# A change to a kernel

A Trainium2 kernel in raw Bass. Each change is traced through the code before it is run; then its result is given, and at the end why.

## The inputs

From the reference program:

~~~python
D_MODEL = 1024
BATCH = 1
SEQ = 256
DEPTH = 2
N_HEADS = 16
N_KV_HEADS = 4
HEAD_DIM = D_MODEL // N_HEADS
GROUP = N_HEADS // N_KV_HEADS
QKV_DIM = (N_HEADS + 2 * N_KV_HEADS) * HEAD_DIM
ROT_DIM = HEAD_DIM // 4
ROPE_THETA = 500000.0
MOBA_BLOCK = 256
MOBA_TOPK = 3
MOBA_QCHUNK = 16
SWA_WINDOW = 128
D_FF = 3584
N_EXPERTS = 8
TOP_K = 2
PLE_DIM = 256
LN_EPS = 1e-5
N_EVEN = (DEPTH + 1) // 2
N_ODD = DEPTH // 2
DN_HEADS = 4
DN_HEAD_DIM = 128
DN_WIDTH = DN_HEADS * DN_HEAD_DIM
DN_CONV = 4
DN_CHUNK = 64
SWA_HEADS = 8
SWA_HEAD_DIM = 64
SWA_WIDTH = SWA_HEADS * SWA_HEAD_DIM
DILATED_CONFIGS = ((128, 1), (512, 4), (2048, 16))
ATTN_BLOCK = 128
ROPE_DIM = SWA_HEAD_DIM // 4
D_MIX = DN_WIDTH + SWA_WIDTH
IN_SPLITS = (3 * DN_WIDTH, DN_WIDTH, DN_HEADS, DN_HEADS, SWA_WIDTH, SWA_WIDTH, SWA_WIDTH)
IN_WIDTH = sum(IN_SPLITS)
D_FF_2 = 2816
FFN_CONV = 3
NORM_EPS = 1e-6
_drawn_inputs = setup_inputs
def setup_inputs(seed=0):
    out = dict(first_inputs(seed))
    for name, value in second_inputs(seed + 1).items():
        if name != "x":
            out[name + "_2"] = value
    return out
def setup_inputs(seed=0):
    import zlib
    import numpy as np
    out = dict(_drawn_inputs(seed))
    spreads = {}
    factors = {'sinks': 5.671, 'post_ffn_norm_2': 3.32}
    for name, (base, spread) in spreads.items():
        noise = np.random.default_rng([zlib.crc32(name.encode()), seed]).standard_normal(out[name].shape)
        drawn = base * np.exp(spread * noise) if base else spread * noise
        out[name] = __import__('jax').numpy.asarray(drawn.astype(out[name].dtype))
    for name, factor in factors.items():
        out[name] = (out[name] * factor).astype(out[name].dtype)
    return out
~~~

## The kernel

This version passes the check below. Parts that the changes do not touch are left out, as marked.

~~~python
from contextlib import ExitStack
import numpy as np
import concourse.bass as bass
from concourse import mybir
F32R = mybir.dt.float32r
F32 = mybir.dt.float32
I32 = mybir.dt.int32
ALU = mybir.AluOpType
ACT = mybir.ActivationFunctionType
AXX = mybir.AxisListType.X
P = 128
S = 256
NT = S // P
DM = 1024
KC = DM // P
NHEAD = 16
DH = 64
# ... lines 18 to 28 left out
DN_H = 4
# ... lines 30 to 56 left out
def constants():
    p = np.arange(P)[:, None]
    f = np.arange(P)[None, :]
    parts = {}
# ... lines 61 to 78 left out
    at, cols, n = {}, [], 0
    for name, a in parts.items():
        a = np.asarray(a, dtype=np.float32)
        at[name] = (n, a.shape[1])
        n += a.shape[1]
        cols.append(a)
    return np.ascontiguousarray(np.concatenate(cols, axis=1)), at
# ... lines 86 to 92 left out
    def new(self, name, step=1):
# ... lines 94 to 110 left out
        self.ev, self.name, self.step, self.n = events, events.tag + name, step, 0
# ... lines 112 to 115 left out
    def mark(self, *key):
        self.n += self.step or 1
        if self.ev.marked is not None:
            self.ev.marked[self] = self.ev.marked.get(self, 0) + (self.step or 1)
            self.ev.plan.in_loop.add((self.name, key))
        self.ev.plan.value[self.name, key] = self.n
        return self.sem, self.step
    def at(self, *key):
        value = self.ev.plan.value
        v = value[self.name, key] if self.ev.plan.counted else value.get((self.name, key), 1)
        if self.counts:
            self.ev.seen = max(self.ev.seen, v + (self.ev.turn is None and (self.name, key) in self.ev.plan.in_loop)
                               * (NE - 1) * self.ev.plan.per.get(self.name, 0))
        if self.ev.turn is not None:
            return self.sem, v + self._turns()
        if (self.name, key) in self.ev.plan.in_loop:
            v += (NE - 1) * self.ev.plan.per.get(self.name, 0)
        return self.sem, v
# ... lines 134 to 147 left out
    def mark(self, *key):
        use = 1
        for before, n in self.ev.plan.opens.get(self.name, ()):
            if before < self.ev.seen:
                use = max(use, n)
        self.ev.plan.value[self.name, key] = use
        if self.ev.marked is not None:
            self.ev.plan.in_loop.add((self.name, key))
        return self.sem, 1
def build_program(nc, A, plan, debug=None):
    cst_np, cst_at = constants()
    NC = cst_np.shape[1]
    with ExitStack() as ctx:
# ... lines 161 to 166 left out
        X = sb("X", [P, NT, DM])
        R = sb("R", [P, NT, DM])
        xT = [sb(f"xT_{part}", [P, KC, S], F32R) for part in ("hi", "lo")]
        aT = [sb(f"aT_{part}", [P, KC, S], F32R) for part in ("hi", "lo")]
# ... lines 171 to 195 left out
        qk2 = vec
# ... lines 197 to 230 left out
        bank = [ctx.enter_context(nc.psum_tensor(f"bank{b}", [P, 512], F32)) for b in range(8)]
        def C(name, a=0, b=None):
            at, n = cst_at[name]
            return cst[:, at + a:at + (n if b is None else b)]
# ... lines 235 to 250 left out
        st6, mv, sd, rstd = sm(NT, 2, 6), sm(NT, 2), sm(NT), sm(NT)
        ss = sm(NT, DN_H)
# ... lines 253 to 259 left out
        tick = sm(9)
        spare = sm(1)
        ba, beta, sp1, sp2, gl = sm(NT, 8), sm(NT, DN_H), sm(NT, DN_H), sm(NT, DN_H), sm(NT, DN_H)
# ... lines 263 to 265 left out
        alog, dtb = sm(2, DN_H), sm(2, DN_H)
# ... lines 267 to 284 left out
            E.groups = Groups(ev, "groups", 1)
# ... lines 286 to 293 left out
        M = events("")
# ... lines 295 to 298 left out
        x_ready = ev.new("x_ready")
# ... lines 300 to 309 left out
        stats, rooted, prenorm, hidden = ev.new("stats"), ev.new("rooted"), ev.new("prenorm"), ev.new("hidden")
# ... lines 311 to 324 left out
        def stream_order():
            for L in range(4):
# ... lines 327 to 334 left out
                else:
                    n = FFN_STEPS[L]
                    gu, dw, pre = ("wu_ffn_gu", "wu_ffn_d", ()) if L == 0 else ("wu_up", "wu_down", (L - 2,))
# ... lines 338 to 347 left out
        def expert_order():
            def gu(f):
# ... lines 350 to 363 left out
        for key, arr, idx in stream_order():
# ... lines 365 to 372 left out
        after = expert_base + NE * TURN
# ... lines 374 to 387 left out
        def index(key, base=None):
            return unit_at[key] if base is None else base + order.index(key)
        order = [k for k, _, _ in EXPERT]
        def unit(E, pe, key, base=None):
# ... lines 392 to 412 left out
        def ahead(E, split, eng, key, base=None):
# ... lines 414 to 469 left out
                                sem, v = M.lo.at("unit", expert_base + (j - RAW) % TURN)
# ... lines 471 to 493 left out
        def _(gp):
# ... lines 495 to 577 left out
            for L in (2, 3):
# ... lines 579 to 583 left out
                if L == 2:
                    load_mask(3)
                    gp.wait_ge(*x_ready.at(2, "ffn", 1))
                    load_layer(3)
            if debug:
                k = 0
                for L, w in debug["dump"]:
                    gp.wait_ge(*x_ready.at(L, w, 1))
                    gp.dma_start(A["dbg"][k].rearrange("(t p) d -> p t d", p=P), X[:, :, :]).then_inc(*stored.mark("dbg", k))
                    k += 1
        @block.tensor
        def _(pe):
            def open_bank(E, b):
                before, n = E.free[b].opened(E.groups)
                if before:
                    pe.wait_ge(E.free[b].sem, n)
                return bank[b]
            def turn_tile(stage, t, ready, scaled=False):
                pe.wait_ge(*ready(t))
                for g in range(2):
                    o = open_bank(M, turn_bank(stage, t, g))
                    for c in range(4):
                        dst, src = o[:, c * P:(c + 1) * P], X[:, t, (4 * g + c) * P:(4 * g + c + 1) * P]
                        if scaled:
                            mm = nc.tensor.matmul(dst, src, diag[:, t, :], start=True, stop=True)
# ... lines 609 to 616 stand in the diff
                        pe.wait_ge(*xs_ready.at(stage, t, g))
            def keep_warm(n, b):
# ... lines 619 to 627 left out
            def part(name, L, units, n, lhs, b0, i, t):
# ... lines 629 to 631 left out
                for kc in range(4 * i, 4 * i + 4):
                    mm = mm3(o[:, :], [a[:, kc, t * P:(t + 1) * P] for a in lhs],
                             [w[:, (kc % 4) * 512:(kc % 4 + 1) * 512] for w in u], kc == 0, kc == KC - 1)
                last = (name, L, n, t) if i else ("unit",) + key
                if i or t:
# ... lines 637 to 644 stand in the diff
                            for kc in range(4 * i, 4 * i + 4):
                                c0 = (kc % 4) * 512 + cols(half, m)
                                mm = mm3(o[half][:, m * S:(m + 1) * S], [w[:, c0:c0 + P] for w in u],
                                         [a[:, kc, :] for a in xT], kc == 0 and m == 0, kc == KC - 1, lone=False)
                        if i == 1:
                            mm.then_inc(*M.groups.mark(*names_b[half]))
                    if i == 0:
                        mm.then_inc(*M.groups.mark(*name_a))
                        released(M, unit_at[key], *name_a)
                    else:
                        released(M, unit_at[key], *names_b[1])
# ... lines 656 to 682 left out
            def turn_heads(L, key, srcs, ready, banks):
                for t in range(NT):
                    pe.wait_ge(*ready(t))
# ... lines 686 to 695 left out
            def mixer(L):
# ... lines 697 to 700 left out
                def block(n, b0):
                    for i in range(2):
                        for t in range(NT):
# ... lines 704 to 717 stand in the diff
                block(1, 0)
                turn_heads(L, 0, queries(0), lambda t: roped.at(L, t, 0), 6)
# ... lines 720 to 743 left out
            def local_attention(L):
# ... lines 745 to 751 left out
                for i in range(7):
# ... lines 753 to 758 left out
                    if i >= 4 and i < 6:
                        if i == 4:
                            for t in range(NT):
                                pe.wait_ge(*M.free[2 + t].at("oT", L, t))
                        part("wo", L, "wo", 0, aT, 0, 0, i - 4)
                out_ready(L, range(4))
                out_projection(L)
            def dense_ffn(L):
                n = FFN_STEPS[L]
# ... lines 768 to 774 stand in the diff
                    for t in tiles:
                        for nb in range(2):
# ... lines 777 to 794 left out
                        down(s, (t,))
            def router():
# ... lines 797 to 802 stand in the diff
                o = open_bank(M, 1)
                for t in range(NT):
# ... lines 805 to 808 left out
                nc.tensor.matmul(o[:, 0:NE], C("before"), memb[:, 0, :], start=True, stop=True)
                nc.tensor.matmul(o[:, NE:2 * NE], ones, memb[:, 0, :], start=True, stop=False)
                nc.tensor.matmul(o[:, NE:2 * NE], C("before"), memb[:, 1, :], start=False, stop=True)
# ... lines 812 to 883 left out
            def delta(L):
                def heads(o, name, t, pair):
                    for h in range(DN_H):
                        mm = pair(o[:, h * P:(h + 1) * P], h)
                    mm.then_inc(*M.groups.mark(name, L, t))
                def product(lhs, rhs):
                    return lambda dst, h: nc.tensor.matmul(dst, lhs(h), rhs(h), start=True, stop=True)
                def turn_feature(c0, t):
                    return lambda dst, h: nc.tensor.transpose(dst, dn["cv"][:, c0 + h, t * P:(t + 1) * P], ident)
# ... lines 893 to 899 left out
                def project(nb, b0, units=range(2)):
# ... lines 901 to 906 stand in the diff
                    nc.tensor.matmul(o[0:16, 0:S], wba_s[:, L - 2, kc, :], xT[0][:, kc, :], start=(kc == 0), stop=False,
                                     skip_group_check=True)
# ... lines 909 to 924 stand in the diff
                pe.wait_ge(*squares.at(L, "k"))
# ... lines 926 to 928 left out
                for t in range(NT):
                    mm = nc.tensor.matmul(o[:, t * DN_H:(t + 1) * DN_H], C("upto"), gl[:, t, :], start=True, stop=True)
# ... lines 931 to 944 left out
                for t in range(NT):
                    heads(open_bank(M, t), "kn", t, turn_feature(DN_H, t))
                for t in range(NT):
                    pe.wait_ge(*M.free[2 + t].at("brow", L, t))
                    heads(open_bank(M, 2 + t), "kk", t, product(lambda h: dn["cv"][:, DN_H + h, t * P:(t + 1) * P],
# ... lines 950 to 958 stand in the diff
                for n in range(LEVELS):
                    for t in range(NT):
                        pe.wait_ge(*inverse.at(L, n, "LT", t))
                        if n == 1:
                            pe.wait_ge(*M.free[t].at("lv", L, 0, "X", t))
# ... lines 964 to 966 left out
                        for h in range(DN_H):
# ... lines 968 to 970 left out
                            else:
# ... lines 972 to 977 stand in the diff
                        part("in", L, "in", filler[0], xT, 6, filler[1], 0)
                    for t in range(NT):
                        pe.wait_ge(*M.free[t].at("lv", L, n, "X", t))
# ... lines 981 to 995 left out
                for t in range(NT):
                    pe.wait_ge(*M.free[t].at("kn", L, t))
                    pe.wait_ge(*M.free[6 + t].at("vn", L, t))
# ... lines 999 to 1035 left out
            def turn_outputs(L):
                for t in range(NT):
# ... lines 1038 to 1041 left out
                    mm.then_inc(*M.groups.mark("oT", L, t))
# ... lines 1043 to 1054 left out
            def embedding_gate(L):
                stage = (L, "ffn")
                def ready(t):
                    return x_ready.at(L, "ffn", t)
                def gate(nb, i, t):
                    part("pg", L, "pg", nb, xT, 2 * nb, i, t)
# ... lines 1061 to 1072 stand in the diff
                gate(1, 0, 1)
                if L == 0:
                    turn_tile((1, "in"), 0, lambda t: x_ready.at(0, "ple", t))
                gate(1, 1, 1)
            for L in range(2):
# ... lines 1078 to 1080 left out
                    pe.wait_ge(*xs_ready.at("first"))
                mixer(L)
# ... lines 1083 to 1090 stand in the diff
                    router()
                    gather(M, "moe", "first")
# ... lines 1093 to 1108 left out
            for L in range(2, 4):
                def enter(which, warm):
                    for t in range(NT):
# ... lines 1112 to 1119 stand in the diff
                enter("mix", WARM_RMS)
                dense_ffn(L)
        @block.scalar
        def _(ac):
            def wait_self(E=M):
                ac.wait_ge(*E.act.last())
            def walk(*key):
                ahead(M, split_hi, ac, key)
            def copy_T(stage, L, t):
                for g in range(2):
                    b = turn_bank(stage, t, g)
                    if L < 2:
                        ac.wait_ge(*M.groups.at("tx", stage, t, g))
                        src = bank[b][:, :].rearrange("p (c n) -> p c n", n=P)
                    else:
                        ac.wait_ge(*M.free[b].at("xT", stage, t, g))
                        src = turned_in[:, 2 * t + g, :, :]
                    nc.scalar.copy(xT[0][:, 4 * g:4 * g + 4, t * P:(t + 1) * P], src) \
                        .then_inc(*M.act.mark("xT", stage, t, g))
            def block_out(name, L, n, b0, dst, scale=1.0):
                for t in range(NT):
                    ac.wait_ge(*M.groups.at(name, L, n, t))
                    nc.scalar.activation(dst[:, t, :], bank[b0 + t][:, :], ACT.Copy, scale=scale) \
                        .then_inc(*M.free[b0 + t].mark(name, L, n, t))
# ... lines 1144 to 1163 left out
            def turned(L, p):
                for e in range(2):
                    ac.wait_ge(*M.groups.at("pt", L, 2 * p + e))
                    if p and e == 0:
                        ac.wait_ge(*M.groups.at("pv", L, p - 1))
                    nc.scalar.copy(att["pt"][:, e, :], bank[6 + e][:, 0:384]).then_inc(*M.free[6 + e].mark("pt", L, 2 * p + e))
            def heads_out(L, p, out0):
                ac.wait_ge(*M.groups.at("pv", L, p))
                nc.scalar.copy(aT[0][:, out0 + p, :], bank[2 + p % 2][:, 0:S]).then_inc(*M.act.mark("aT", L, p))
            def mixer(L):
# ... lines 1174 to 1185 left out
                walk("qkv", L, 3)
                exps(L, 0)
# ... lines 1188 to 1199 stand in the diff
                for t in range(NT):
                    ac.wait_ge(*M.groups.at("oT", L, t))
# ... lines 1202 to 1213 stand in the diff
                ac.wait_ge(*stats.at(L, which, t))
# ... lines 1215 to 1225 stand in the diff
                wait_self()
                for name, th, nb, b, key in halves:
                    if th == t:
                        ac.wait_ge(*M.groups.at(name, L, *key))
                        nc.scalar.activation(junk[:, t, nb * 512:(nb + 1) * 512], bank[b][:, :], ACT.Square,
                                             accum_out=ss[:, t, nb:nb + 1]).then_inc(*M.act.mark("sq", L, which, nb, t))
                root(L, which, t, ss[:, t, 0:1], 1.0 / DM, C("rms_eps"))
            def dense_act(L):
                n = FFN_STEPS[L]
                for s in range(n):
                    b = 4 + 2 * (s % 2)
                    walk("gu", L, s, 0)
                    if L == 0:
                        ac.wait_ge(*M.groups.at("gu", L, s, 0))
# ... lines 1240 to 1249 left out
                    for half, buf in enumerate((ffn["cbg"], ffn["cbv"])):
                        ac.wait_ge(*M.groups.at("gu", L, s, half))
# ... lines 1252 to 1255 left out
                        ins.then_inc(*M.act.mark("tap", L, s, half))
# ... lines 1257 to 1270 left out
            def experts(E, tag, base):
                def walk(*key):
                    ahead(E, split_hi, ac, key, base)
# ... lines 1274 to 1277 left out
                def silu(f):
# ... lines 1279 to 1287 left out
                def turned(f):
                    ac.wait_ge(*E.groups.at(tag, "tr", f))
                    if f >= 2:
                        ac.wait_ge(*E.groups.at(tag, "dn", f - 2))
                    nc.scalar.copy(hTe[0][:, f % 2, :], bank[2 + f % 2][:, :]).then_inc(*E.act.mark(tag, "hTe", f))
# ... lines 1293 to 1309 left out
            def delta(L):
                def tap(j, b):
                    ac.wait_ge(*M.groups.at("cv", L, j))
                    for m in range(2):
                        ins = nc.scalar.activation(dn["cv"][:, 2 * j + m, :], bank[b][:, m * S:(m + 1) * S], ACT.Identity,
                                                   scale=cw[:, L - 2, 2 * j + m, 3:4])
                    ins.then_inc(*M.act.mark("tap", L, j))
                def silu(j, b):
                    ac.wait_ge(*M.free[b].at("cv", L, j))
                    v = dn["cv"][:, 2 * j:2 * j + 2, :].rearrange("p a b -> p (a b)")
                    nc.scalar.activation(v, v, ACT.Silu).then_inc(*M.act.mark("silu", L, j))
                def square(name, dst, j0):
# ... lines 1322 to 1337 stand in the diff
                square("k", dn["sqk"], 2)
                walk("in", L, 0)
                tap(0, 2)
                tap(1, 3)
                ac.wait_ge(*M.groups.at("ssk", L))
                nc.scalar.activation(ssk.rearrange("p a b -> p (a b)"), bank[6][:, 0:N_DN], ACT.Sqrt, bias=C("rms_eps")) \
# ... lines 1344 to 1349 left out
                nc.scalar.activation(expg, ngc, ACT.Exp, scale=-1.0).then_inc(*M.act.mark("expg", L))
                ac.wait_ge(*decay.at(L, "last"))
                nc.scalar.activation(kdsc, kdsc, ACT.Exp).then_inc(*M.act.mark("kdsc", L))
# ... lines 1353 to 1368 left out
                block_out("in", L, 3, 4, dn["z"])
# ... lines 1370 to 1372 left out
                    nc.scalar.activation(dn["z"][:, t, :], dn["z"][:, t, :], ACT.Silu).then_inc(*M.act.mark("zs", L, t))
# ... lines 1374 to 1388 stand in the diff
                nc.scalar.copy(dn["u"][:, 0:DN_H, :].rearrange("p a b -> p (a b)"), bank[0][:, :]).then_inc(*M.free[0].mark("u", L, 0))
# ... lines 1390 to 1395 left out
                for t in range(NT):
                    ac.wait_ge(*(M.free[4].at("o0", L) if t == 0 else M.free[7].at("o1", L)))
                    for h in range(DN_H):
                        ins = nc.scalar.activation(dn["AT"][:, t * DN_H + h, :], dn["o"][:, t * DN_H + h, :], ACT.Square, accum_out=ss[:, t, h:h + 1])
# ... lines 1400 to 1405 stand in the diff
            M.ev.seen = V.ev.seen = 0
# ... lines 1407 to 1416 left out
            for L in range(2):
# ... lines 1418 to 1439 left out
                else:
# ... lines 1441 to 1446 left out
                    for t in range(NT):
                        ac.wait_ge(*x_ready.at(L, "mix", t))
# ... lines 1449 to 1451 left out
                    nc.scalar.activation(w2, w2, ACT.Exp).then_inc(*M.act.mark("w2"))
# ... lines 1453 to 1483 left out
                sigmoid(1, 0)
# ... lines 1485 to 1496 stand in the diff
                for t in range(NT):
# ... lines 1498 to 1523 left out
        def _(ve):
# ... lines 1525 to 1527 left out
            def step(ins, E=M, *key):
                ins.then_inc(*E.dve.mark(*key))
# ... lines 1530 to 1532 left out
            def walk(*key):
                ahead(M, split_lo, ve, key)
            def rest_T(stage, L, t):
                for g in range(2):
# ... lines 1537 to 1539 left out
                    cols = slice(t * P, (t + 1) * P)
# ... lines 1541 to 1548 left out
            def vec_row(v):
                s = v % VSLOTS
                ve.wait_ge(vecs[s].sem, 16 * (v // VSLOTS + 1))
                return vec[:, s, :]
# ... lines 1553 to 1575 left out
            def scores(L, p):
# ... lines 1577 to 1587 left out
                if L == 1:
# ... lines 1589 to 1592 left out
                    ins = V_.tensor_tensor(esink[:, i, :, :], nmax[:, i, :, :], sinks[:, 2 * p:2 * p + 2].unsqueeze(2).to_broadcast(two), ALU.add)
                    ins.then_inc(*maxed.mark(p))
            def normalise(L, p):
# ... lines 1596 to 1600 left out
                for q, (a, c) in enumerate(((0, P), (P, 3 * P))):
                    pr = att["pr"][:, i, :, a:c]
                    ins = V_.tensor_tensor(pr, pr, rden[:, i, :, q:q + 1].to_broadcast([P, 2, c - a]), ALU.mult)
                ins.then_inc(*probs.mark(L, p))
            def heads_rest(L, p, out0):
                ve.wait_ge(*M.groups.at("pv", L, p))
                ve.wait_ge(*M.act.at("aT", L, p))
                V_.tensor_tensor(aT[1][:, out0 + p, :], bank[2 + p % 2][:, 0:S], aT[0][:, out0 + p, :].bitcast(F32), ALU.subtract) \
                    .then_inc(*M.free[2 + p % 2].mark("pv", L, p))
            def mixer(L):
# ... lines 1611 to 1622 left out
                for i in range(2, 12):
                    if i < 8:
                        scores(L, i)
                    if i < 9:
                        normalise(L, i - 1)
# ... lines 1628 to 1642 stand in the diff
                        heads_rest(L, i - 4, 4)
            def norm_tile(L, which, v, t, take):
                for nb in range(2):
                    take(t, nb)
                    step(V_.bn_stats(st6[:, t, nb, :], R[:, t, nb * 512:(nb + 1) * 512]))
                sync()
                V_.bn_aggr(mv[:, t, :], st6[:, t, :, :].rearrange("p a b -> p (a b)")).then_inc(*stats.mark(L, which, t))
                ve.wait_ge(*stats.at(L, which, t))
                g, b = vec_row(v), vec_row(v + 1)
                ins = V_.scalar_tensor_tensor(R[:, t, :], R[:, t, :], mv[:, t, 0:1], g, ALU.subtract, ALU.mult)
# ... lines 1653 to 1658 left out
                chain(V_.reciprocal(rstd[:, t:t + 1], sd[:, t:t + 1]))
                V_.scalar_tensor_tensor(X[:, t, :], R[:, t, :], rstd[:, t:t + 1], b, ALU.mult, ALU.add) \
# ... lines 1661 to 1679 stand in the diff
                chain(V_.reciprocal(rstd[:, t:t + 1], sd[:, t:t + 1]))
                V_.tensor_scalar(diag[:, t, :], ident, rstd[:, t:t + 1], None, ALU.mult).then_inc(*prenorm.mark(L, which, t))
# ... lines 1682 to 1690 left out
            def dense_dve(L):
                n = FFN_STEPS[L]
                for s in range(n):
                    b = 4 + 2 * (s % 2)
                    walk("gu", L, s, 0)
                    if L == 0:
                        ve.wait_ge(*M.free[b].at("sg", L, s))
                        ve.wait_ge(*M.groups.at("gu", L, s, 1))
# ... lines 1699 to 1707 left out
                    for half, buf in enumerate((ffn["cbg"], ffn["cbv"])):
                        ve.wait_ge(*M.groups.at("gu", L, s, half))
                        ve.wait_ge(*M.act.at("tap", L, s, half))
# ... lines 1711 to 1716 left out
                        for m in range(2):
                            c = half * 22 + 2 * s + m
                            ins = V_.scalar_tensor_tensor(buf[:, s % 2, m, 2:S], o[:, m * S:m * S + S - 2], fcw[:, c, 0:1],
# ... lines 1720 to 1798 left out
                def walk(*key):
                    ahead(E, split_lo, ve, key, base)
# ... lines 1801 to 1838 left out
            def delta(L):
                def conv(j, b):
                    ve.wait_ge(*M.groups.at("cv", L, j))
                    ve.wait_ge(*M.act.at("tap", L, j))
                    for tap in (2, 1, 0):
                        d = 3 - tap
                        for m in range(2):
                            c = 2 * j + m
                            ins = V_.scalar_tensor_tensor(dn["cv"][:, c, d:S], bank[b][:, m * S:m * S + S - d],
                                                          cw[:, L - 2, c, tap:tap + 1], dn["cv"][:, c, d:S], ALU.mult, ALU.add)
                            if tap or not m:
                                step(ins)
                        if tap:
                            sync()
                    ins.then_inc(*M.free[b].mark("cv", L, j))
# ... lines 1854 to 1859 stand in the diff
                chain(V_.tensor_tensor(sp1, ba[:, :, DN_H:8], dtb[:, L - 2:L - 1, :].to_broadcast([P, NT, DN_H]), ALU.add))
# ... lines 1861 to 1868 stand in the diff
                V_.scalar_tensor_tensor(gl, sp2, -1.0, gl, ALU.mult, ALU.mult).then_inc(*decay.mark(L, "g"))
# ... lines 1870 to 1877 stand in the diff
                sync()
# ... lines 1879 to 1884 left out
                for t in range(NT):
                    ve.wait_ge(*M.groups.at("grow", L, t))
                    gr = bank[4 + t][:, :].rearrange("p (h n) -> p h n", n=P)
                    if t == 0:
                        V_.tensor_tensor(kdsc, gr[:, :, P - 1], ngc[:, 0, :], ALU.add).then_inc(*decay.mark(L, "last"))
# ... lines 1890 to 1903 left out
                ve.wait_ge(*M.act.at("silu", L, 3))
# ... lines 1905 to 1927 left out
                def token_values():
                    for t in range(NT):
                        ve.wait_ge(*M.groups.at("vn", L, t))
# ... lines 1931 to 1933 left out
                        ins.then_inc(*M.free[6 + t].mark("vn", L, t))
                half = [slice(t * DN_H, (t + 1) * DN_H) for t in range(NT)]
                def level_block(n, t):
                    if n:
                        ve.wait_ge(*M.groups.at("lv", L, n - 1, "X", t))
                    V_.tensor_tensor(dn["LT"][:, half[t], :], dn["AT"][:, half[t], :],
                                     msk[:, n * P:(n + 1) * P].unsqueeze(1).to_broadcast([P, DN_H, P]), ALU.mult).then_inc(*inverse.mark(L, n, "LT", t))
# ... lines 1941 to 1943 left out
                token_keys()
# ... lines 1945 to 1951 stand in the diff
                    step(V_.tensor_tensor(dn["DT"][:, half[t], :], idb, dn["LT"][:, half[t], :], ALU.subtract))
                    ve.wait_ge(*M.groups.at("lv", L, 0, "X", t))
                    V_.tensor_tensor(dn["D"][:, half[t], :], idb, bank[t][:, :].rearrange("p (h n) -> p h n", n=P), ALU.subtract) \
                        .then_inc(*M.free[t].mark("lv", L, 0, "X", t))
                    ve.wait_ge(*M.free[t].at("lv", L, 0, "X", t))
# ... lines 1957 to 1962 stand in the diff
                chain(V_.tensor_scalar(rq, rq, float(P) ** -0.5, None, ALU.mult))
                chain(V_.tensor_tensor(rq2, rq, rq, ALU.mult))
                for n in range(1, LEVELS):
                    if n + 1 < LEVELS:
                        level_blocks(n + 1)
                    for t in range(NT):
                        for which, b, dst in (("D", 2 + t, dn["D"]), ("DT", 4 + t, dn["DT"])):
# ... lines 1970 to 1972 left out
                            V_.tensor_tensor(dst[:, half[t], :], dst[:, half[t], :], bank[b][:, :].rearrange("p (h n) -> p h n", n=P),
                                             ALU.subtract).then_inc(*M.free[b].mark("lv", L, n, which, t))
# ... lines 1975 to 1986 left out
                V_.tensor_tensor(dn["vn"].rearrange("p a b -> p (a b)"), dn["u"][:, DN_H:, :].rearrange("p a b -> p (a b)"),
                                 bank[5][:, :], ALU.subtract).then_inc(*M.free[5].mark("ws", L))
# ... lines 1989 to 1995 left out
                V_.tensor_tensor(o1, o1, bank[7][:, :], ALU.add).then_inc(*M.free[7].mark("o1", L))
                ve.wait_ge(*M.act.at("oss", L))
                V_.tensor_tensor(ss, ss, rq2, ALU.mult).then_inc(*decay.mark(L, "ss"))
# ... lines 1999 to 2043 left out
            for L in range(2):
# ... lines 2045 to 2061 left out
                norm_tile(L, "mix", 4 * L, 0, take_wo)
                walk("wo", L, 1)
                norm_tile(L, "mix", 4 * L, 1, take_wo)
# ... lines 2065 to 2079 left out
                else:
# ... lines 2081 to 2106 left out
                    def take_rows(t, nb):
                        ve.wait_ge(*high_in[t].at(t))
                        ve.wait_ge(*low_added.at(t))
                        cols = slice(nb * 512, (nb + 1) * 512)
# ... lines 2111 to 2115 left out
                def gated_by(nb, t):
# ... lines 2117 to 2122 left out
                    ins = V_.tensor_tensor(x, x, att["sg"][:, 2 * nb + t, :], ALU.add)
# ... lines 2124 to 2156 left out
                post_tile(L, "mix", 4 + 2 * L, 0, wo_halves)
                walk("wo", L, 1)
                pre_scale(L, "mix", "pre", 0)
                post_tile(L, "mix", 4 + 2 * L, 1, wo_halves)
# ... lines 2161 to 2186 left out
        both = np.stack([w.reshape(lead + (2, 4, P, n, 256)) for w in (g, u)], axis=-2)
        both = both.transpose(tuple(range(k)) + (k + 3, k, k + 2, k + 1, k + 4, k + 5))
# ... lines 2189 to 2209 left out
    for L in range(2):
        rowsv += [np32("ln_mix_g")[L], np32("ln_mix_b")[L], np32("ln_ffn_g")[L], np32("ln_ffn_b")[L]]
    for L in range(2):
# ... lines 2213 to 2257 left out
~~~

## The check

Each version is built for the chip and then run in the instruction-level simulator with its race detector on. The run must end, and the outputs must be finite and agree with the reference within bounds. A version can fail by a data race, a semaphore race, a deadlock, NaN or inf, wrong values, a read of memory that it has not written, or a refusal by the build. The simulator fills memory that was never written with NaN and refuses most reads of bytes that still belong to an earlier tile. The race detector takes semaphore waits and drains, with what follows from them, as order. Queue order serves between TensorE's matmuls and transposes, except in the row-tile case below; on another engine it does not order a compute instruction's write after an earlier compute instruction's read, whatever the distance. It also counts as data races, when nothing orders them, two engines on one PSUM bank and 32-partition quadrant, reads included; two matmuls from different row tiles of one tiling mode into one bank and quadrant; and two Pool instructions in which different Q7 cores both read or both write the same 16 partitions, the cores being counted from each operand's start partition. A wait on an engine's compute instruction covers its earlier compute instructions. Most reads of SBUF or PSUM bytes last written under another tensor's name are refused, padding included.

## Change 1, to the kernel above

~~~diff
--- before.py
+++ after.py
@@ -609,8 +609,8 @@
                         else:
                             mm = nc.tensor.transpose(dst, src, ident)
                     mm.then_inc(*M.groups.mark("tx", stage, t, g))
-            def tile_ready(stage, t):
-                for g in range(2):
+            def tile_ready(stage, t, parts=range(2)):
+                for g in parts:
                     if stage[0] < 2:
                         pe.wait_ge(*M.free[turn_bank(stage, t, g)].at("xT", stage, t, g))
                     else:
@@ -637,8 +637,11 @@
                     mm.then_inc(*M.groups.mark(*last))
                 if t:
                     released(M, unit_at[key], *last)
-            def features(o, key_a, key_b, cols, name_a, names_b, units=range(2)):
+            def features(o, key_a, key_b, cols, name_a, names_b, units=range(2), stage=None):
                 for i, key in ((i, (key_a, key_b)[i]) for i in units):
+                    if stage:
+                        for t in range(NT):
+                            tile_ready(stage, t, (i,))
                     u = unit(M, pe, key)
                     for half in range(2):
                         for m in range(2):
@@ -704,14 +707,15 @@
                             part("qkv", L, "qkv", n, xT, b0, i, t)
                 stage = (L, "in")
                 if L:
-                    tile_ready(stage, 0)
+                    tile_ready(stage, 0, (0,))
                 part("qkv", L, "qkv", 2, xT, 0, 0, 0)
                 if L:
                     turn_tile(stage, 1, lambda t: x_ready.at(L - 1, "ple", t))
+                    tile_ready(stage, 0, (1,))
                 part("qkv", L, "qkv", 2, xT, 0, 1, 0)
-                if L:
-                    tile_ready(stage, 1)
                 for i in range(2):
+                    if L:
+                        tile_ready(stage, 1, (i,))
                     part("qkv", L, "qkv", 2, xT, 0, i, 1)
                 block(0, 2)
                 turn_heads(L, "k", keys, lambda t: roped.at(L, t, NHEAD), 6)
@@ -768,7 +772,8 @@
                 def gate_up(s):
                     o = [open_bank(M, 4 + 2 * (s % 2) + half) for half in range(2)]
                     features(o, ("gu", L, s, 0), ("gu", L, s, 1), lambda half, m: half * 256 + m * P,
-                             ("unit", "gu", L, s, 0), [("gu", L, s, 0), ("gu", L, s, 1)])
+                             ("unit", "gu", L, s, 0), [("gu", L, s, 0), ("gu", L, s, 1)],
+                             stage=None if s else (L, "mix"))
                 def down(s, tiles=range(NT)):
                     d = unit(M, pe, ("dn", L, s))
                     pe.wait_ge(*hidden.at(L, s))
@@ -797,6 +802,9 @@
                 pe.wait_ge(*wsmall.at("wr"))
                 o = open_bank(M, 0)
                 for kc in range(KC):
+                    if kc % 4 == 0:
+                        for t in range(NT):
+                            tile_ready((1, "mix"), t, (kc // 4,))
                     mm = mm3(o[0:NE, 0:S], [w[:, kc, :] for w in wr_s], [a[:, kc, :] for a in xT], kc == 0, kc == KC - 1)
                 mm.then_inc(*M.groups.mark("router"))
                 pe.wait_ge(*M.free[0].at("router"))
@@ -901,6 +909,11 @@
                     features([bank[b0 + j] for j in range(2)], ("in", L, 2 * nb), ("in", L, 2 * nb + 1),
                              lambda j, m: (2 * j + m) * P, ("unit", "in", L, 2 * nb),
                              [("cv", L, 2 * nb), ("cv", L, 2 * nb + 1)], units)
+                for j in range(2):
+                    open_bank(M, j)
+                project(1, 0, (0,))
+                for t in range(NT):
+                    tile_ready((L, "in"), t, (1,))
                 pe.wait_ge(*wsmall.at("wba"))
                 o = open_bank(M, 6)
                 for kc in range(KC):
@@ -909,16 +922,13 @@
                     mm = nc.tensor.matmul(o[0:8, 0:S], wba_s[:, L - 2, kc, 0:8], xT[1][:, kc, :], start=False, stop=(kc == KC - 1),
                                           skip_group_check=True)
                 mm.then_inc(*M.groups.mark("ba", L))
-                for j in range(2):
-                    open_bank(M, j)
-                project(1, 0, (0,))
+                project(1, 0, (1,))
                 pe.wait_ge(*M.free[6].at("ba", L))
                 o = open_bank(M, 7)
                 for t in range(NT):
                     mm = nc.tensor.matmul(o[:, t * 8:t * 8 + 8], dn["baT"][:, t * P:(t + 1) * P], C("fold")[0:16, :],
                                           start=True, stop=True)
                 mm.then_inc(*M.groups.mark("ba8", L))
-                project(1, 0, (1,))
                 for j in range(2):
                     open_bank(M, 2 + j)
                 project(0, 2)
@@ -950,9 +960,6 @@
                                                                 lambda h: dn["kb"][:, h, t * P:(t + 1) * P]))
                 for t in range(NT):
                     part("in", L, "in", 3, xT, 4, 1, t)
-                pe.wait_ge(*M.act.at("silu", L, 5))
-                for t in range(NT):
-                    heads(open_bank(M, 6 + t), "vn", t, turn_feature(2 * DN_H, t))
                 for t in range(NT):
                     heads(open_bank(M, 4 + t), "kq", t, product(lambda h: dn["cv"][:, DN_H + h, t * P:(t + 1) * P],
                                                                 lambda h: dn["cv"][:, h, t * P:(t + 1) * P]))
@@ -972,6 +979,9 @@
                                 mm = nc.tensor.matmul(o[:, h * P:(h + 1) * P], dn["LT"][:, i, :], dn["D"][:, i, :], start=True, stop=True)
                         mm.then_inc(*M.groups.mark("lv", L, n, "X", t))
                     if n == 0:
+                        pe.wait_ge(*M.act.at("silu", L, 5))
+                        for t in range(NT):
+                            heads(open_bank(M, 6 + t), "vn", t, turn_feature(2 * DN_H, t))
                         continue
                     filler = {2: (4, 0), 3: (4, 1), 4: (5, 0), 5: (5, 1)}.get(n)
                     if filler:
@@ -1061,12 +1071,14 @@
                 embeddings(L, 0)
                 turn_tile(stage, 0, ready)
                 embeddings(L, 1)
-                tile_ready(stage, 0)
+                tile_ready(stage, 0, (0,))
                 gate(0, 0, 0)
                 turn_tile(stage, 1, ready)
+                tile_ready(stage, 0, (1,))
                 gate(0, 1, 0)
-                tile_ready(stage, 1)
+                tile_ready(stage, 1, (0,))
                 gate(0, 0, 1)
+                tile_ready(stage, 1, (1,))
                 gate(0, 1, 1)
                 gate(1, 0, 0)
                 gate(1, 1, 0)
@@ -1083,8 +1095,6 @@
                 turn_tile((L, "mix"), 0, lambda t: x_ready.at(L, "mix", t))
                 keep_warm(WARM_LN, 6)
                 turn_tile((L, "mix"), 1, lambda t: x_ready.at(L, "mix", t))
-                for t in range(NT):
-                    tile_ready((L, "mix"), t)
                 if L == 0:
                     dense_ffn(0)
                 else:
@@ -1112,8 +1122,9 @@
                         if t:
                             keep_warm(warm, turn_bank((L, which), 1, 0))
                         turn_tile((L, which), t, lambda t: prenorm.at(L, which, t), True)
-                    for t in range(NT):
-                        tile_ready((L, which), t)
+                    if which == "in":
+                        for t in range(NT):
+                            tile_ready((L, which), t, (0,))
                 enter("in", 0 if L == 2 else WARM_RMS)
                 delta(L)
                 local_attention(L)
@@ -1188,12 +1199,12 @@
                 copy_heads(L, 1, 6, att["qT"][:, 4:8, :])
                 exps(L, 1)
                 for i in range(2, 12):
+                    if i >= 4:
+                        heads_out(L, i - 4, 0)
+                    if i < 10:
+                        turned(L, i - 2)
                     if i < 8:
                         exps(L, i)
-                    if i < 10:
-                        turned(L, i - 2)
-                    if i >= 4:
-                        heads_out(L, i - 4, 0)
             def local_attention(L):
                 copy_heads(L, 0, 0, local_qT)
                 copy_heads(L, "k", 6, local_kT)
@@ -1202,12 +1213,12 @@
                     nc.scalar.copy(aT[0][:, 0:4, t * P:(t + 1) * P], bank[2 + t][:, :].rearrange("p (c n) -> p c n", n=P)) \
                         .then_inc(*M.act.mark("oT", L, t))
                 for i in range(8):
+                    if i >= 4:
+                        heads_out(L, i - 4, 4)
+                    if 2 <= i < 6:
+                        turned(L, i - 2)
                     if i < 4:
                         exps(L, i)
-                    if 2 <= i < 6:
-                        turned(L, i - 2)
-                    if i >= 4:
-                        heads_out(L, i - 4, 4)
             def want_root():
                 nc.scalar.activation(spare, C("rms_eps"), ACT.Sqrt)
             def root(L, which, t, src, scale, eps):
@@ -1215,11 +1226,15 @@
                 nc.scalar.activation(sd[:, t:t + 1], src, ACT.Sqrt, bias=eps, scale=scale).then_inc(*rooted.mark(L, which, t))
             def norm_root(L, which, t):
                 root(L, which, t, mv[:, t, 1:2], 1.0, C("ln_eps"))
-            def sum_squares(L, which, t, ready):
+            def squares_of(L, which, t, ready):
                 wait_self()
                 ac.wait_ge(*ready)
                 nc.scalar.activation(junk[:, t, :], X[:, t, :], ACT.Square, accum_out=ss[:, t, 0:1]).then_inc(*M.act.mark("ss", L, which, t))
-                wait_self()
+            def sum_squares(L, which, t, ready):
+                squares_of(L, which, t, ready)
+                root_of(L, which, t)
+            def root_of(L, which, t):
+                ac.wait_ge(*M.act.at("ss", L, which, t))
                 nc.scalar.activation(sd[:, t:t + 1], ss[:, t, 0:1], ACT.Sqrt, bias=C("rms_eps"), scale=1.0 / DM) \
                     .then_inc(*rooted.mark(L, which, t))
             def half_squares(L, which, t, halves):
@@ -1322,16 +1337,16 @@
                     ac.wait_ge(*M.act.at("silu", L, j0 + 1))
                     nc.scalar.activation(dst, dn["cv"][:, 2 * j0:2 * j0 + 4, :], ACT.Square).then_inc(*squares.mark(L, name))
                 ac.wait_ge(*params.at("cw", L))
+                nc.scalar.activation(gl, alog[:, L - 2:L - 1, :].to_broadcast([P, NT, DN_H]), ACT.Exp).then_inc(*M.act.mark())
                 ac.wait_ge(*M.groups.at("ba", L))
                 nc.scalar.copy(dn["baT"], bank[6][0:16, 0:S]).then_inc(*M.free[6].mark("ba", L))
                 walk("in", L, 2)
+                tap(2, 0)
+                tap(3, 1)
                 ac.wait_ge(*decay.at(L, "y"))
                 nc.scalar.activation(eb, eb, ACT.Exp, scale=-1.0).then_inc(*M.act.mark("eb", L))
-                nc.scalar.activation(gl, alog[:, L - 2:L - 1, :].to_broadcast([P, NT, DN_H]), ACT.Exp).then_inc(*M.act.mark())
-                tap(2, 0)
                 ac.wait_ge(*M.act.at("eb", L))
                 nc.scalar.activation(eb[:, :, DN_H:8], eb[:, :, DN_H:8], ACT.Ln, bias=1.0).then_inc(*M.act.mark("sp", L))
-                tap(3, 1)
                 walk("in", L, 3)
                 silu(2, 0)
                 silu(3, 1)
@@ -1374,15 +1389,14 @@
                 ac.wait_ge(*M.free[7].at("ssq", L))
                 nc.scalar.activation(ssq, ssq, ACT.Sqrt, bias=C("rms_eps")).then_inc(*M.act.mark("rq", L))
                 for n in range(1, LEVELS):
+                    if n == 4:
+                        block_out("in", L, 4, 6, qk2[:, :, 0:512], DH ** -0.5)
                     for t in range(NT):
                         ac.wait_ge(*M.groups.at("lv", L, n, "X", t))
                         nc.scalar.copy(dn["Xl"][:, t * DN_H:(t + 1) * DN_H, :], bank[t][:, :].rearrange("p (h n) -> p h n", n=P)) \
                             .then_inc(*M.free[t].mark("lv", L, n, "X", t))
-                    if n in (3, 5):
-                        walk("in", L, 8 + n - 3)
-                    if n == 4:
-                        block_out("in", L, 4, 6, qk2[:, :, 0:512], DH ** -0.5)
-                        walk("in", L, 9)
+                    if n in (3, 4, 5):
+                        walk("in", L, 5 + n)
                 block_out("in", L, 5, 6, qk2[:, :, 512:1024])
                 walk("in", L, 11)
                 ac.wait_ge(*M.groups.at("u", L, 0))
@@ -1400,6 +1414,7 @@
                 ins.then_inc(*M.act.mark("oss", L))
                 ac.wait_ge(*decay.at(L, "ss"))
                 nc.scalar.activation(rn8, ss, ACT.Sqrt, bias=C("rms_eps"), scale=1.0 / P).then_inc(*M.act.mark("ort", L))
+                nc.scalar.activation(spare, C("rms_eps"), ACT.Exp)
                 walk("in", L, 12)
                 block_out("in", L, 6, 2, att["qn"][:, :, 1024:1536])
                 walk("in", L, 13)
@@ -1485,12 +1500,14 @@
                 walk("pg", L, 2)
                 if L == 0:
                     copy_T((1, "in"), 1, 0)
+                else:
+                    squares_of(2, "in", 0, x_ready.at(1, "ple", 0))
                 sigmoid(1, 1)
             for L in range(2, 4):
                 if L == 2:
                     want_root()
-                    for t in range(NT):
-                        sum_squares(L, "in", t, x_ready.at(1, "ple", t))
+                    root_of(L, "in", 0)
+                    sum_squares(L, "in", 1, x_ready.at(1, "ple", 1))
                     ac.wait_ge(*params.at("prew", 3))
                     nc.scalar.copy(wba_s[:, :, :, 0:8], wba[:, :, :, :]).then_inc(*M.act.mark("wba"))
                     walk("pg", 1, 3)
@@ -1628,15 +1645,16 @@
                     if i >= 4:
                         heads_rest(L, i - 4, 0)
             def local_attention(L):
-                for t in range(NT):
-                    ve.wait_ge(*M.groups.at("oT", L, t))
-                    ve.wait_ge(*M.act.at("oT", L, t))
-                    V_.tensor_tensor(aT[1][:, 0:4, t * P:(t + 1) * P], bank[2 + t][:, :].rearrange("p (c n) -> p c n", n=P),
-                                     aT[0][:, 0:4, t * P:(t + 1) * P].bitcast(F32), ALU.subtract) \
-                        .then_inc(*M.free[2 + t].mark("oT", L, t))
                 for i in range(8):
                     if i < 4:
                         scores(L, i)
+                    if i == 1:
+                        for t in range(NT):
+                            ve.wait_ge(*M.groups.at("oT", L, t))
+                            ve.wait_ge(*M.act.at("oT", L, t))
+                            V_.tensor_tensor(aT[1][:, 0:4, t * P:(t + 1) * P], bank[2 + t][:, :].rearrange("p (c n) -> p c n", n=P),
+                                             aT[0][:, 0:4, t * P:(t + 1) * P].bitcast(F32), ALU.subtract) \
+                                .then_inc(*M.free[2 + t].mark("oT", L, t))
                     if 1 <= i < 5:
                         normalise(L, i - 1)
                     if i >= 4:
@@ -1661,19 +1679,19 @@
                     .then_inc(*x_ready.mark(L, which, t))
             def post_tile(L, which, v, t, halves):
                 mine = [(nb, b, name, key) for name, th, nb, b, key in halves if th == t]
+                w = vec_row(v)
+                for nb, b, name, key in mine:
+                    ve.wait_ge(*M.groups.at(name, L, *key))
+                    cols = slice(nb * 512, (nb + 1) * 512)
+                    step(V_.tensor_tensor(R[:, t, cols], bank[b][:, :], w[:, cols], ALU.mult))
                 ve.wait_ge(*M.act.at("sq", L, which, 1, t))
                 V_.tensor_tensor(ss[:, t, 0:1], ss[:, t, 0:1], ss[:, t, 1:2], ALU.add).then_inc(*stats.mark(L, which, t))
                 ve.wait_ge(*rooted.at(L, which, t))
                 chain(V_.reciprocal(rstd[:, t:t + 1], sd[:, t:t + 1]))
-                w = vec_row(v)
+                V_.scalar_tensor_tensor(X[:, t, :], R[:, t, :], rstd[:, t:t + 1], X[:, t, :], ALU.mult, ALU.add) \
+                    .then_inc(*x_ready.mark(L, which, t))
                 for nb, b, name, key in mine:
-                    ve.wait_ge(*M.groups.at(name, L, *key))
-                    cols = slice(nb * 512, (nb + 1) * 512)
-                    V_.scalar_tensor_tensor(R[:, t, cols], bank[b][:, :], rstd[:, t:t + 1], w[:, cols], ALU.mult, ALU.mult) \
-                        .then_inc(*M.free[b].mark(name, L, nb, t))
-                for nb, b, name, key in mine:
-                    ve.wait_ge(*M.free[b].at(name, L, nb, t))
-                V_.tensor_tensor(X[:, t, :], X[:, t, :], R[:, t, :], ALU.add).then_inc(*x_ready.mark(L, which, t))
+                    V_.memset(tick[:, nb:nb + 1], 0.0).then_inc(*M.free[b].mark(name, L, nb, t))
             def pre_scale(L, which, rt, t):
                 ve.wait_ge(*rooted.at(L, rt, t))
                 ve.wait_ge(*x_ready.at(*((L, "mix", t) if which == "mix" else (1, "ple", t) if L == 2 else (2, "ffn", t))))
@@ -1854,6 +1872,8 @@
                 def spread(dst, src, key):
                     V_.tensor_copy(dst, src.rearrange("p a b -> p (a b)").unsqueeze(2).to_broadcast([P, N_DN, P])) \
                         .then_inc(*decay.mark(L, key))
+                walk("in", L, 2)
+                conv(2, 0)
                 ve.wait_ge(*M.groups.at("ba8", L))
                 V_.tensor_copy(ba.rearrange("p a b -> p (a b)"), bank[7][:, 0:16]).then_inc(*M.free[7].mark("ba8", L))
                 ve.wait_ge(*M.free[7].at("ba8", L))
@@ -1861,8 +1881,8 @@
                 step(V_.tensor_scalar(sp2, sp1, 0.0, None, ALU.max))
                 step(V_.tensor_copy(eb[:, :, 0:DN_H], ba[:, :, 0:DN_H]))
                 V_.scalar_tensor_tensor(eb[:, :, DN_H:8], sp1, -1.0, sp1, ALU.mult, ALU.max).then_inc(*decay.mark(L, "y"))
-                walk("in", L, 2)
-                conv(2, 0)
+                conv(3, 1)
+                walk("in", L, 3)
                 ve.wait_ge(*M.act.at("sp", L))
                 step(V_.tensor_scalar(beta, eb[:, :, 0:DN_H], 1.0, None, ALU.add))
                 chain(V_.tensor_tensor(sp2, sp2, eb[:, :, DN_H:8], ALU.add))
@@ -1870,8 +1890,6 @@
                 step(V_.reciprocal(beta, beta))
                 ve.wait_ge(*decay.at(L, "g"))
                 spread(dn["gB"], gl, "gB")
-                conv(3, 1)
-                walk("in", L, 3)
                 walk("in", L, 0)
                 conv(0, 2)
                 conv(1, 3)
@@ -1945,7 +1963,6 @@
                 decayed("kk", 2, dn["AT"])
                 level_blocks(0)
                 decayed("kq", 4, dn["qk"])
-                walk("in", L, 6)
                 idb = ident.unsqueeze(1).to_broadcast([P, DN_H, P])
                 for t in range(NT):
                     ve.wait_ge(*inverse.at(L, 0, "LT", t))
@@ -1957,6 +1974,7 @@
                     sync()
                     level_block(1, t)
                 token_values()
+                walk("in", L, 6)
                 walk("in", L, 7)
                 ve.wait_ge(*M.act.at("rq", L))
                 chain(V_.reciprocal(rq, ssq))
~~~

### Trace

1. The hunks, in order.
- `tile_ready` gains `parts`. `features` gains `stage`. The mixer, dense FFN, router, delta, embedding gate and `enter` then wait for xT by half g.
- PE delta: `project(1, 0, (0,))` moves ahead of the "ba" group (bank 6), and unit 1 moves ahead of "ba8" (bank 7). The "vn" transposes (banks 6, 7) move into level n == 0.
- ACT mixer and local attention: `heads_out`, `turned` and `exps` are reordered. `sum_squares` is split into `squares_of` and `root_of`.
- ACT delta: the `gl` Exp moves earlier, taps 2 and 3 move before the "y" wait, `block_out(... 4, 6 ...)` precedes the Xl copies at n == 4, and a spare Exp is added.
- ACT at L == 1: `squares_of(2, "in", 0, ...)` comes before `sigmoid(1, 1)`.
- DVE: the oT remainder moves to i == 1. `post_tile` is rewritten (banks in `halves`, R, X, tick, free[b]). conv 2 and 3, `walk("in", L, 3)` and `walk("in", L, 6)` move.

2. `tile_ready` by halves. `part(..., i, t)` reads `a[:, kc, t*P:(t+1)*P]` for kc in 4*i to 4*i+3, and `copy_T` writes `xT[0][:, 4*g:4*g+4, t*P:...]`. Half i therefore needs exactly g == i. In the mixer for L = 1, tile 0 waits (0,) before unit 0 and (1,) before unit 1, and tile 1 does the same. In `features` with `stage`, both t are awaited for i, matching `a[:, kc, :]`. The router waits at kc = 0 and kc = 4. These read every byte after its wait.

3. Delta needs both halves for "ba". `enter("in")` waits half 0 for both t; `project(1, 0, (0,))` reads kc 0..3; half 1 is awaited next; "ba" reads kc 0..7. `project(1, 0, (1,))` follows. `enter("mix")` now waits nothing itself, but `gate_up(0)` passes `stage=(L, "mix")`, so s = 0 is covered and later s follow on the same queue. Closed.

4. Does the delta reorder form a cycle? PE: unit 0 of project 1, "ba", unit 1 (marks cv 2 and 3), then a wait for the free of "ba", then "ba8". ACT: `gl` Exp, wait "ba", copy baT, `walk("in", L, 2)`, taps 2 and 3, which need cv 2 and 3; PE reaches those without any later ACT work. DVE: walk 2, conv(2, 0), needing cv 2 and tap 2, then "ba8", then "y", then conv(3, 1). ACT's wait for "y" comes after both taps. The unit needed by project (1,) is ("in", L, 3); before the change its cv 2 mark was also needed ahead of `walk("in", L, 3)`, since `tap(2, 0)` preceded that walk. No cycle appears. The body of `ahead` is left out.

5. `gl` Exp moved earlier: is gl overwritten while still read? The earlier readers belong to layer 2, and layer 3 starts behind x_ready and prenorm of that layer. DVE's rewrite of gl follows its wait on "sp", a later ACT instruction than the Exp. Closed.

6. "vn" at n == 0: PE waits silu 5, opens banks 6 and 7, and marks "vn"; DVE runs `token_values()` after its level-0 loop, which needs only X of level 0, issued before vn. It closes as to order.

7. The `squares_of` split: `root_of` waits `M.act.at("ss", L, which, t)` before reading ss, and the sd write follows. For tile 0 the square is issued at L == 1 after x_ready(1, "ple", 0). Closed by that wait.

8. `post_tile`, old order. DVE first executes `ve.wait_ge(*M.act.at("sq", L, which, 1, t))`, and only afterwards reads `bank[b]` in the product with rstd and w. ACT's `half_squares` reads the same banks: `ac.wait_ge(*M.groups.at(name, L, *key))`, then `activation(junk..., bank[b][:, :], ACT.Square, ...)` marked ("sq", L, which, nb, t). So nb = 0 and nb = 1 were both squared before DVE touched either bank.

9. `post_tile`, new order. For each nb, DVE executes `ve.wait_ge(*M.groups.at(name, L, *key))` and then `tensor_tensor(R[:, t, cols], bank[b][:, :], w[:, cols], ALU.mult)`. The wait on "sq" now comes after both products. Question: does some other line order DVE's product against ACT's Square on bank b? For L = 2, which = "mix", t = 0, nb = 0: PE marks the group; ACT's wait on that value passes and the Square reads bank b; DVE's wait on the same value passes and the product reads all 128 partitions of bank b. `half_squares` is unchanged and waits on its own act marks and the group only; its wait cannot cover DVE's product. `vec_row` waits on a DMA semaphore. Neither engine waits on the other until "sq", which follows DVE's reads. The pair is unordered for nb = 0 and again for nb = 1, in all four quadrants.

10. Does read against read matter? The Trainium skill's PSUM page states that ScalarE and VectorE on one bank and quadrant at once raise PSUM_COLLISION, reads included, and the check counts that pair as a data race. Elsewhere the code orders such pairs: `heads_rest` waits `act.at("aT")`, and `conv` waits `act.at("tap")`.

11. Rest of `post_tile`: the R products are marked by `step`, and the later `chain` on the reciprocal precedes the read of R. The definition of `chain` is left out. The free marks move to memsets of tick after the "sq" wait, so PE reopens a bank after both readers; key counts are unchanged, two per t.

12. Reordered attention loops on ACT: `heads_out(i-4)` and `turned(i-2)` keep their group waits; moving the oT remainder to i == 1 keeps its two waits, and PE waits free "oT" at i = 4. No fault is seen.

13. Weighing: the waits traced above leave no cycle, no unwritten read and no changed arithmetic beyond rounding order. The unordered ACT and DVE reads of the wo and down banks in `post_tile` occur on every schedule in layers 2 and 3. The forecast is that the race detector reports a PSUM bank conflict between the Square and the R product.

Verdict before the run: it fails with a data race (chance of passing: 4 in 100).

### Result

The version failed with a data race.

~~~text
PsumBankConflict: PSUM bank conflict (core 0): Activation READ(bank0) and the earlier DVE READ(bank0) both use PSUM bank 0, partitions 0-31, and nothing orders them: the earlier instruction is DVE instruction #1271 and engine Activation is only synchronized with DVE instructions through #1269.
Prior Instruction I-15442 : DVE TensorTensor wait:S[groups]>=748 out=[dt.float32@R_set:[[2048, 128], [1, 512]]] in=[dt.float32@bank0_set:[[512, 128], [1, 512]], dt.float32@vec_set:[[2048, 128], [1, 512]]] op=AluOpType.mult  update:S[dve_step]++1
Current Instruction I-12567 : ACT Activation wait:S[groups]>=748 out=[dt.float32@arena_set+7680:[[10240, 128], [1, 512]], dt.float32@small_set+162:[[704, 128], [1, 1]]] in=[dt.float32@bank0_set:[[512, 128], [1, 512]], 0, 1, 0] func=ActivationFunctionType.Square  update:S[act_step]++1
~~~

## Trying a fix

Step 9 found it: on bank0 the `post_tile` product (I-15442) and the `half_squares` Square (I-12567) both wait only for `groups` >=748. Activation is synchronized through DVE #1269, not #1271. Each product needs its own half's "sq" wait, which covers every bank in `halves`.

~~~diff
--- before.py
+++ after.py
@@ -1684,4 +1684,5 @@
                     ve.wait_ge(*M.groups.at(name, L, *key))
                     cols = slice(nb * 512, (nb + 1) * 512)
+                    ve.wait_ge(*M.act.at("sq", L, which, nb, t))
                     step(V_.tensor_tensor(R[:, t, cols], bank[b][:, :], w[:, cols], ALU.mult))
                 ve.wait_ge(*M.act.at("sq", L, which, 1, t))
~~~

Each product now follows the Square of its own half, in both tiles, in "mix" and "ffn". `half_squares` waits on its own marks and on the group, never on these products, so no cycle arises. No count or space changes. The later wait for half 1 still guards `ss`. The remaining risk is a hidden fault behind this stop: the `tick` memsets, whose other uses are left out, the reordered attention loops, or the moved "vn" groups. Chance of passing: 77 in 100.

The patched version passed the check.

The run confirms that the added wait clears the race; no chip run was made. It cures the fault and gives up the overlap of each product with its own half's Square. The forecast's "never on these products" is false: `half_squares` ends in `root`, whose `ac.wait_ge(*stats.at(L, which, t))` covers both products. It follows both Squares, so no cycle forms. No hunk was tested alone; the `tick` remark guesses at left-out lines.

## Why change 1 failed

The deciding rule is the check's: two engines on one PSUM bank and 32-partition quadrant, reads included, must be ordered. The Trainium skill's PSUM page states the same for the chip. Before the change, the wait on `M.act.at("sq", L, which, 1, t)` stood ahead of both bank reads.

A chip would be harmed if the reads overlapped: the page reports measured ScalarE-read with VectorE-read collisions, ending in status 1004 and mostly wrong data. This kernel on a chip: not run.

The trace in hindsight. Step 9 decided it, with step 8 for the old order and step 10 for the rule that reads count. Its remark that `half_squares` waits "on its own act marks and the group only" is false: the closing call of `root` waits on `stats`. That wait stands after the Squares, so it does not order them against the products, and the conclusion of step 9 holds.

Step 13's "occur on every schedule" holds for the missing order, which no timing supplies; whether the two reads overlap in time depends on timing.

Steps 4 and 11 lean on left-out lines, the bodies of `ahead` and `chain`. Step 12's "No fault is seen" and step 6's closing were argued from the printed waits. The patched version passed with only `post_tile` altered, so the check found no fault in those reorderings as they stand together.

To carry over. When a change moves an engine's PSUM access ahead of its wait on another engine that uses the same bank and 32-partition quadrant, check that a wait or drain, or what follows from them, still orders the two accesses, even if both are reads; sharing the matmul's group wait does not.
